# A change to a kernel

A Trainium2 kernel in Tile. Each change is traced through the code before it is run; then its result is given, and at the end why.

## The reference

~~~python
import math
import jax, jax.numpy as jnp
from jax import lax
import numpy as np
D_MODEL = 1024
BATCH = 1
SEQ = 512
DEPTH = 2
CHUNK = 64
Q_BLOCK = 128
EPS = 1e-6
ROPE_THETA = 10000.0
SB_HEAD_DIM = 64
SB_WIDTH = D_MODEL // 2
SB_HEADS = SB_WIDTH // SB_HEAD_DIM
DF_HEAD_DIM = 64
DF_WIDTH = D_MODEL - SB_WIDTH
DF_HEADS = DF_WIDTH // (2 * DF_HEAD_DIM)
MIX_WIDTH = SB_WIDTH + DF_WIDTH
PROJ_WIDTH = 3 * SB_WIDTH + 3 * DF_WIDTH
D_FF = 4 * D_MODEL
kernel_name = "hybrid_stickbreak_diffattn_sqrelu"
def rmsnorm(x, g):
    xf = x.astype(jnp.float32)
    y = xf * lax.rsqrt(jnp.mean(xf * xf, axis=-1, keepdims=True) + EPS) * g.astype(jnp.float32)
    return y.astype(x.dtype)
def rope(x, pos):
    d = x.shape[-1]
    inv = 1.0 / (ROPE_THETA ** (jnp.arange(0, d, 2, dtype=jnp.float32) / d))
    ang = pos.astype(jnp.float32)[:, None] * inv[None, :]
    ang = jnp.concatenate([ang, ang], axis=-1)
    shape = (1, x.shape[1]) + (1,) * (x.ndim - 3) + (d,)
    cos = jnp.cos(ang).reshape(shape)
    sin = jnp.sin(ang).reshape(shape)
    xf = x.astype(jnp.float32)
    x1, x2 = xf[..., : d // 2], xf[..., d // 2:]
    rot = jnp.concatenate([-x2, x1], axis=-1)
    return (xf * cos + rot * sin).astype(x.dtype)
def stick_breaking_attention(q, k, v):
    B, S, H, d = q.shape
    nb = S // Q_BLOCK
    scale = d ** -0.5
    kh = k.transpose(0, 2, 1, 3)
    vh = v.transpose(0, 2, 1, 3)
    qb = q.transpose(0, 2, 1, 3).reshape(B, H, nb, Q_BLOCK, d).transpose(2, 0, 1, 3, 4)
    kpos = jnp.arange(S)
    qpos = kpos.reshape(nb, Q_BLOCK)
    def block(args):
        qblk, qp = args
        z = jnp.einsum('bhqd,bhkd->bhqk', qblk, kh).astype(jnp.float32) * scale
        strict = kpos[None, :] < qp[:, None]
        log_beta = jax.nn.log_sigmoid(z)
        log_keep = jnp.where(strict, jax.nn.log_sigmoid(-z), 0.0)
        between = lax.cumsum(log_keep, axis=log_keep.ndim - 1, reverse=True) - log_keep
        w = jnp.where(strict, jnp.exp(log_beta + between), 0.0)
        return jnp.einsum('bhqk,bhkd->bhqd', w.astype(vh.dtype), vh)
    out = lax.map(block, (qb, qpos))
    return out.transpose(1, 0, 3, 2, 4).reshape(B, S, H * d)
def differential_attention(q, k, v, lam):
    B, S, H, _, d = q.shape
    dv = v.shape[-1]
    nb = S // Q_BLOCK
    scale = d ** -0.5
    kh = k.transpose(0, 2, 3, 1, 4)
    vh = v.transpose(0, 2, 1, 3)
    qb = q.transpose(0, 2, 3, 1, 4).reshape(B, H, 2, nb, Q_BLOCK, d).transpose(3, 0, 1, 2, 4, 5)
    kchunk = jnp.arange(S) // CHUNK
    qpos = jnp.arange(S).reshape(nb, Q_BLOCK)
    neg = jnp.finfo(jnp.float32).min
    def block(args):
        qblk, qp = args
        s = jnp.einsum('bhmqd,bhmkd->bhmqk', qblk, kh).astype(jnp.float32) * scale
        allowed = kchunk[None, :] <= (qp // CHUNK)[:, None]
        p = jax.nn.softmax(jnp.where(allowed, s, neg), axis=-1)
        attn = p[:, :, 0] - lam * p[:, :, 1]
        return jnp.einsum('bhqk,bhkd->bhqd', attn.astype(vh.dtype), vh)
    out = lax.map(block, (qb, qpos))
    return out.transpose(1, 0, 3, 2, 4).reshape(B, S, H, dv)
def setup_inputs(seed: int = 0) -> dict:
    key = jax.random.key(seed)
    ks = jax.random.split(key, 14)
    f32 = jnp.float32
    out_scale = (2.0 * DEPTH) ** -0.5
    x = jax.random.normal(ks[0], (BATCH, SEQ, D_MODEL), f32)
    w_in = jax.random.normal(ks[1], (DEPTH, D_MODEL, PROJ_WIDTH), f32) * D_MODEL ** -0.5
    w_o = jax.random.normal(ks[2], (DEPTH, MIX_WIDTH, D_MODEL), f32) * (MIX_WIDTH ** -0.5) * out_scale
    attn_norm = 1.0 + 0.02 * jax.random.normal(ks[3], (DEPTH, D_MODEL), f32)
    subln_norm = 1.0 + 0.02 * jax.random.normal(ks[4], (DEPTH, 2 * DF_HEAD_DIM), f32)
    lam_q1 = 0.1 * jax.random.normal(ks[5], (DEPTH, DF_HEAD_DIM), f32)
    lam_k1 = 0.1 * jax.random.normal(ks[6], (DEPTH, DF_HEAD_DIM), f32)
    lam_q2 = 0.1 * jax.random.normal(ks[7], (DEPTH, DF_HEAD_DIM), f32)
    lam_k2 = 0.1 * jax.random.normal(ks[8], (DEPTH, DF_HEAD_DIM), f32)
    mlp_norm = 1.0 + 0.02 * jax.random.normal(ks[9], (DEPTH, D_MODEL), f32)
    w_ff1 = jax.random.normal(ks[10], (DEPTH, D_MODEL, D_FF), f32) * D_MODEL ** -0.5
    w_ff2 = jax.random.normal(ks[11], (DEPTH, D_FF, D_MODEL), f32) * (D_FF ** -0.5) * out_scale
    final_norm = 1.0 + 0.02 * jax.random.normal(ks[12], (D_MODEL,), f32)
    return {"x": x, "w_in": w_in, "w_o": w_o, "attn_norm": attn_norm,
            "subln_norm": subln_norm, "lam_q1": lam_q1, "lam_k1": lam_k1,
            "lam_q2": lam_q2, "lam_k2": lam_k2, "mlp_norm": mlp_norm,
            "w_ff1": w_ff1, "w_ff2": w_ff2, "final_norm": final_norm}
def reference(x, w_in, w_o, attn_norm, subln_norm, lam_q1, lam_k1, lam_q2, lam_k2,
              mlp_norm, w_ff1, w_ff2, final_norm):
    B, S, _ = x.shape
    pos = jnp.arange(S)
    splits = np.cumsum([SB_WIDTH, SB_WIDTH, SB_WIDTH, DF_WIDTH, DF_WIDTH]).tolist()
    for l in range(DEPTH):
        h = rmsnorm(x, attn_norm[l])
        proj = jnp.einsum('bsd,de->bse', h, w_in[l])
        sb_q, sb_k, sb_v, df_q, df_k, df_v = jnp.split(proj, splits, axis=-1)
        sb_out = stick_breaking_attention(
            sb_q.reshape(B, S, SB_HEADS, SB_HEAD_DIM),
            sb_k.reshape(B, S, SB_HEADS, SB_HEAD_DIM),
            sb_v.reshape(B, S, SB_HEADS, SB_HEAD_DIM))
        lambda_init = 0.8 - 0.6 * math.exp(-0.3 * l)
        lam = (jnp.exp(jnp.sum(lam_q1[l].astype(jnp.float32) * lam_k1[l].astype(jnp.float32)))
               - jnp.exp(jnp.sum(lam_q2[l].astype(jnp.float32) * lam_k2[l].astype(jnp.float32)))
               + lambda_init)
        dq = rope(df_q.reshape(B, S, DF_HEADS, 2, DF_HEAD_DIM), pos)
        dk = rope(df_k.reshape(B, S, DF_HEADS, 2, DF_HEAD_DIM), pos)
        dvv = df_v.reshape(B, S, DF_HEADS, 2 * DF_HEAD_DIM)
        df_heads = differential_attention(dq, dk, dvv, lam)
        df_out = (rmsnorm(df_heads, subln_norm[l]) * (1.0 - lambda_init)).reshape(B, S, DF_WIDTH)
        mixed = jnp.concatenate([sb_out, df_out.astype(sb_out.dtype)], axis=-1)
        x = x + jnp.einsum('bse,ed->bsd', mixed, w_o[l])
        h = rmsnorm(x, mlp_norm[l])
        u = jnp.square(jax.nn.relu(jnp.einsum('bsd,df->bsf', h, w_ff1[l])))
        x = x + jnp.einsum('bsf,fd->bsd', u, w_ff2[l])
    return rmsnorm(x, final_norm)
_drawn_inputs = setup_inputs
def setup_inputs(seed=0):
    import zlib
    import numpy as np
    out = dict(_drawn_inputs(seed))
    spreads = {}
    factors = {'attn_norm': 4.3, 'subln_norm': 8.0, 'mlp_norm': 3.566, 'final_norm': 2.888}
    for name, (base, spread) in spreads.items():
        noise = np.random.default_rng([zlib.crc32(name.encode()), seed]).standard_normal(out[name].shape)
        drawn = base * np.exp(spread * noise) if base else spread * noise
        out[name] = __import__('jax').numpy.asarray(drawn.astype(out[name].dtype))
    for name, factor in factors.items():
        out[name] = (out[name] * factor).astype(out[name].dtype)
    return out
~~~

## The kernel

This version passes the check below. Parts that the changes do not touch are left out, as marked.

~~~python
import math
from contextlib import ExitStack
import concourse.bass as bass
import concourse.tile as tile
from concourse import mybir
from concourse.masks import make_identity
from concourse._compat import with_exitstack
F32 = mybir.dt.float32
F32R = mybir.dt.float32r
BF16 = mybir.dt.bfloat16
AF = mybir.ActivationFunctionType
ALU = mybir.AluOpType
AX = mybir.AxisListType
PSUM = bass.MemoryType.PSUM
P = 128
S = 512
D = 1024
L = 2
FF = 4096
KC = D // P
FC = FF // P
GROUPS = 4
GP = FC // GROUPS // 2
EPS = 1e-6
SCALE = 0.125
NEG = -1.0e30
MMC = 0.000422
ORDER = ("d0", "w0", "d1", "d2", "d3", "w2", "s0", "u0", "s1", "s2", "s3", "u2")
LAG2, LAG3, KSB = 2, 3, 8
MTB = 1
TB = 6
WARM = 8
RA, RB = (24, 26), (32, 31)
MAN = ()
_CTX = {}
DLY_R, DLY_D, DLY_S, DLY_Q = 3.5, 10.2, 9.0, 6.0
TAIL, ATT, DENSE, CAP = 6.0, 53.0, 145.0, 0.1
FORMS = ("11", "x3", "x2", "21", "x1", "x4", "22")
FORMS2 = ("11", "x3", "21", "x2", "x1", "x4", "22")
SIDE = {"11": 0, "x4": 1, "21": 2, "x1": 3, "x3": 4, "x2": 5, "22": 6}
HOME = {"11": 0, "x1": 0, "x3": 1, "x2": 1, "x4": 1, "22": 2, "21": 2}
CHAIN = {"11": "X", "x2": "X", "x1": "X", "22": "X", "x3": "V", "x4": "V", "21": "Y"}
SUMS = {"11": (1, 0), "x3": (0, 1), "x2": (0, 0), "21": (1, 0), "x1": (0, 1), "x4": (0, 0), "22": (1, 1)}
QUADS = ("11", "12", "22", "21")
SBQ, SBK, SBV, DFQ, DFK, DFV = (i * 512 for i in range(6))
def _unit_list():
    units = []
    def qk(l, cq, ck, b):
        units.append(("p", l, cq + b * P))
        units.append(("p", l, ck + b * P))
    for l in range(L):
        for item in ORDER:
# ... lines 53 to 58 left out
            else:
                for half in range(2):
                    units.append(("v", l, (SBV if item[0] == "u" else DFV) + b * P, half))
        for half in (1, 0):
            for j in range(4):
                units.append(("o", l, half, j))
        for g in range(GROUPS):
            if g == 0:
                units.extend(("1", l, f) for f in range(2 * GP))
            else:
                units.extend(("s", l, g, j, form) for j in range(2) for form in FORMS)
            for form in FORMS2:
                for c in range(GP // 2):
                    units.append(("f", l, g, form, c))
    return units
_UNITS = _unit_list()
_INDEX = {u: i for i, u in enumerate(_UNITS)}
_RING = [i for i, u in enumerate(_UNITS) if u[0] not in "fs"]
_SLOT = {u: n for n, u in enumerate(_RING)}
_QUAD = [(l, g, q, c) for l in range(L) for g in range(GROUPS) for c in range(GP // 2) for q in QUADS]
_FIRST = [(l, g, j, q) for l in range(L) for g in range(1, GROUPS) for j in range(2) for q in QUADS]
class _Weights:
    def __init__(self, nc, dram, rawp, splp):
        self.nc, self.dram, self.rawp = nc, dram, rawp
        self.loaded = self.split = self.used = self.turn = 0
        self.raw, self.tiles, self.home, self.then = {}, {}, {}, {}
        self.depth = 3
        self.limit = len(_RING) // L
        self.eager = False
        self.pools = [splp]
        self.owner = {}
        self.rest_of = {}
    def load(self, n):
        while self.loaded < min(n, self.limit):
            i = _RING[self.loaded]
            t = self.rawp.tile([P, 1024], F32, tag="raw", name=f"raw{i}")
            self.nc.sync.dma_start(t, self.dram[self.loaded])
            self.raw[i] = t
            self.loaded += 1
    def round(self, o, src):
        if self.eager:
            return self.nc.vector.tensor_copy(o, src)
        return self.nc.scalar.activation(o, src, AF.Copy)
    def split_part(self, i, a, b):
# ... lines 103 to 105 left out
        if i not in self.tiles:
# ... lines 107 to 109 left out
            hi = self.pools[k // 2].tile([P, 1024], F32R, tag="whi", name=f"whi{i}")
            lo = self.pools[k // 2].tile([P, 1024], F32R, tag="wlo", name=f"wlo{i}")
# ... lines 112 to 115 left out
        self.last = h, nc.vector.tensor_tensor(
            out=lo[:, a:b], in0=raw[:, a:b], in1=hi[:, a:b].bitcast(F32), op=ALU.subtract)
    def spot(self, i):
        n = 2 * len(self.pools) if _UNITS[i][0] in "1fs" else 2
        return self.turn % n if self.turn < n else 0
# ... lines 121 to 135 left out
    def next(self, kind, alone=False):
        i = self.used
        assert _UNITS[i][0] in kind
        self.used += 1
        if i > 0 and not alone:
            self.do_split(i + 2 * len(self.pools), i)
        return self.tiles.pop(i)
@with_exitstack
def trunk(ctx, tc, opened, xT, w, w2, w1, gfin, lamv, cos, sin, out):
    nc = tc.nc
    cp = ctx.enter_context(tc.tile_pool(name="cp", bufs=1))
    wraw = ctx.enter_context(tc.tile_pool(name="wraw", bufs=3))
    wspl = ctx.enter_context(tc.tile_pool(name="wspl", bufs=2))
    ps = ctx.enter_context(tc.tile_pool(name="ps", bufs=2, space=PSUM))
    dp = ctx.enter_context(tc.tile_pool(name="dp", bufs=1, space=bass.MemoryType.DRAM))
    banks = {"t": 2, "mm": 2, "s": 3, "o": 1}
    turn = [0]
    ring = [0]
    def bank(tag, name):
        if tag == "any":
            tag = ("mm", "s", "s", "mm", "s")[turn[0] % 5]
            turn[0] += 1
        ring[0] += tag == "s"
        return ps.tile([P, 512], F32, tag=tag, name=name, bufs=banks[tag])
    if MAN:
        ctx.enter_context(tc.manual_schedule(engines={getattr(mybir.EngineType, e) for e in MAN}))
    W = _Weights(nc, w, wraw, wspl)
    cp.tile([P, 32], F32, tag="lead", name="lead")
    begin = cp.tile([P, 192], F32, tag="begin", name="begin")
    g_all, W.first = begin[:, 0:64], begin[:, 64:192]
    x = cp.tile([P, KC, S], F32, tag="x", name="x")
    h_hi = cp.tile([P, KC, S], F32R, tag="h_hi", name="h_hi")
    h_lo = cp.tile([P, KC, S], F32R, tag="h_lo", name="h_lo")
    norms = cp.tile([P, 2, S], F32, tag="norms", name="norms")
    ssq, rbc = norms[:, 0, :], norms[:, 1, :]
    waves = cp.tile([P, 2, S], F32, tag="waves", name="waves")
    cos_t, sin_t = waves[:, 0, :], waves[:, 1, :]
    edge = cp.tile([P, S], F32, tag="edge", name="edge")
    ident = edge[:, 384:512]
    lam_sm = cp.tile([P, L, 2], F32, tag="lamsm", name="lam_sm")
    lam_ex = cp.tile([P, L, 2], F32, tag="lamex", name="lam_ex")
    raws = [wraw.tile([P, 1024], F32, tag="raw", name=f"raw{i}") for i in range(2)]
# ... lines 178 to 188 left out
    mhalf = cp.tile([P, 4], F32, tag="mhalf", name="mhalf")
    nc.vector.memset(mhalf, -0.5)
    nc.gpsimd.memset(edge[:, 0:384], 0.0)
    prime = cp.tile([P, 1], F32, tag="prime", name="prime")
# ... lines 193 to 197 left out
    def gcol(which, l, c):
        i = {"attn": l * 8, "mlp": 16 + l * 8, "final": 32, "sub": 40 + l}[which] + c
        return g_all[:, i : i + 1]
    nlam = cp.tile([P, L], F32, tag="nlam", name="nlam")
    gsub = cp.tile([P, L], F32, tag="gsub", name="gsub")
    rcol = cp.tile([P, 4], F32, tag="rcol", name="rcol")
    ms = cp.tile([P, 4], F32, tag="ms", name="ms")
    mean = cp.tile([P, 4], F32, tag="mean", name="mean")
    r2 = cp.tile([P, 4], F32, tag="r2", name="r2")
    fin = cp.tile([P, 24], F32, tag="fin", name="fin")
    cp.tile([P, 24], F32, tag="trail", name="trail")
    def split(hi, lo, src):
        a = nc.scalar.activation(hi, src, AF.Copy)
        nc.vector.tensor_tensor(out=lo, in0=src, in1=hi.bitcast(F32), op=ALU.subtract)
        return a
    def split_less(hi, lo, src):
        a = nc.scalar.activation(hi, src, AF.Copy, scale=-1.0)
        nc.vector.scalar_tensor_tensor(
            out=lo, in0=src, scalar=-1.0, in1=hi.bitcast(F32), op0=ALU.mult, op1=ALU.subtract)
        return a
    def make_h(c, g):
        a = nc.scalar.activation(h_hi[:, c, :], x[:, c, :], AF.Copy, scale=g)
        return a, nc.vector.scalar_tensor_tensor(
            out=h_lo[:, c, :], in0=x[:, c, :], scalar=g, in1=h_hi[:, c, :].bitcast(F32),
            op0=ALU.mult, op1=ALU.subtract)
    def add_sq(c, first, sqt, eng=nc.gpsimd):
        if first:
            return nc.scalar.activation(ssq, x[:, c, :], AF.Square), None
        sq = sqt("sq")
        s = nc.scalar.activation(sq, x[:, c, :], AF.Square)
        return s, eng.tensor_tensor(out=ssq, in0=ssq, in1=sq, op=ALU.add)
    def behind(a, b):
        tc.add_manual_dep(a.ins, b.ins.name, mybir.DependencyInfo(
            mybir.DependencyClass.NoSync, mybir.DependencyReason.DATA), reason="order")
# ... lines 232 to 245 left out
    def rms_square(src, name):
        pt = bank("t", "rs_" + name)
        for j in range(4):
            nc.tensor.transpose(pt[:, j * P : (j + 1) * P], src[:, j * P : (j + 1) * P], ident)
        nc.vector.tensor_reduce(out=mean, in_=pt.rearrange("p (j f) -> p j f", j=4), axis=AX.X, op=ALU.add)
        nc.vector.tensor_scalar(out=mean, in0=mean, scalar1=1.0 / D, scalar2=EPS, op0=ALU.mult, op1=ALU.add)
        nc.vector.reciprocal(r2, mean)
    def rms_b(bc, name, col, tag="t"):
        pt = bank(tag, "rb_" + name)
        for j in range(4):
            nc.tensor.transpose(pt[:, j * P : (j + 1) * P], col[:, j : j + 1].to_broadcast([P, P]), ident)
        nc.scalar.copy(bc, pt)
    def three(pt, a, b, first, last, goes_on=False):
        ah, al = a
        bh, bl = b
        nc.tensor.matmul(pt, ah, bh, start=first, stop=False, skip_group_check=goes_on)
        nc.tensor.matmul(pt, ah, bl, start=False, stop=False, skip_group_check=goes_on)
        nc.tensor.matmul(pt, al, bh, start=False, stop=last, skip_group_check=goes_on)
    def hpair(c):
        return h_hi[:, c, :], h_lo[:, c, :]
    def wpair(u, c, n=P):
        return u[0][:, c * n : (c + 1) * n], u[1][:, c * n : (c + 1) * n]
    def block(name, tag="mm"):
        pt = bank(tag, name)
        u = W.next("px" if name[0] == "p" else "1")
        for c in range(KC):
            three(pt, wpair(u, c), hpair(c), c == 0, c == KC - 1)
            yield pt if c == KC - 1 else None
    def constants(a2):
        nc.sync.dma_start(cos_t, cos)
        nc.sync.dma_start(sin_t, sin)
        lam_in = a2.tile([P, L * 4 * 64], F32, tag="t", name="lam_in", bufs=TB)
        nc.sync.dma_start(lam_in, lamv.partition_broadcast(P))
        lam4 = lam_in.rearrange("p (l j d) -> p l j d", l=L, j=4)
        lam_pr = a2.tile([P, L, 2, 128], F32, tag="t", name="lam_pr", bufs=TB)[:, :, :, 0:64]
# ... lines 281 to 291 left out
    for l in range(L):
        with ExitStack() as actx:
            am = actx.enter_context(tc.tile_pool(name=f"am{l}", bufs=1))
            ap_ = actx.enter_context(tc.tile_pool(name=f"at{l}", bufs=1))
            a2 = actx.enter_context(tc.tile_pool(name=f"a2{l}", bufs=2))
            a3 = actx.enter_context(tc.tile_pool(name=f"a3{l}", bufs=2))
            md_hi = am.tile([P, 4, S], F32R, tag="mdh", name=f"mdh{l}")
            md_lo = ap_.tile([P, 4, S], F32R, tag="mdl", name=f"mdl{l}")
            vs = ap_.tile([P, 4, 8, P], F32R, tag="vs", name=f"vs{l}")
            vd_hi = ap_.tile([P, 4, 512], F32R, tag="vdh", name=f"vdh{l}")
            vd_lo = ap_.tile([P, 4, 512], F32R, tag="vdl", name=f"vdl{l}")
            ms_hi, ms_lo = vd_hi, vd_lo
            xh, xl = (ap_.tile([P, 896], F32R, tag=f"x{n}", name=f"x{n}{l}") for n in "hl")
            zh, zl = (ap_.tile([P, 512], F32R, tag=f"z{n}", name=f"z{n}{l}") for n in "hl")
            nc.gpsimd.memset(zh[:, 0:128].bitcast(F32), 0.0)
            nc.gpsimd.memset(zl[:, 0:128].bitcast(F32), 0.0)
            def tt(name):
                return a2.tile([P, S], F32, tag="t", name=name, bufs=TB)
            def parts(name):
                return a2.tile([P, 2, 2, S], F32R, tag="hl", name=name)
# ... lines 312 to 402 left out
            def defer(delay, fn):
                later.append((clock[0] + delay, fn))
                later.sort(key=lambda e: e[0])
            def stack_tiles(kind, b, which):
                nm = f"{l}{kind}{b}{which}"
                out = [a2.tile([P, 2, S], F32R, tag="st" + which, name="st" + nm)]
                if which == "k":
                    out.append(a2.tile([P, 2, S], F32R, tag="kl", name="kl" + nm))
                stacks[(kind, b, which)] = out
                return out
            def move(dst, src):
                nc.sync.dma_start(dst.bitcast(F32), src.bitcast(F32))
# ... lines 415 to 423 left out
                def stack():
                    st = stack_tiles(kind, b, which)
                    for m in range(2):
                        r = slice(64 * m, 64 * m + 64)
                        if which == "q":
                            move(st[0][:, m, :], hl[r, :, :])
                        else:
                            for half in range(2):
                                move(st[half][:, m, :], hl[r, half, :].unsqueeze(1).to_broadcast([64, 2, S]))
# ... lines 433 to 463 left out
            def scores(pt, st, m, i):
                wd = P * (i + 1)
                wp = max(wd, 256)
                q = st["q"][0]
                k, kl = st["k"]
                qs = slice(i * P, (i + 1) * P)
                nc.tensor.matmul(pt[:, 0:wp], q[:, m, qs], k[:, m, 0:wp], start=True, stop=False)
                nc.tensor.matmul(pt[:, 0:wp], q[:, m, qs], kl[:, m, 0:wp], start=False, stop=True)
            def s1_sb(u):
# ... lines 473 to 475 left out
                for i in (2 * half, 2 * half + 1):
# ... lines 477 to 480 left out
                    keep = a2.tile([P, S], F32, tag="ks", name="keep" + nm, bufs=KSB)
                    sig = a2.tile([P, S], F32, tag="ks", name="sig" + nm, bufs=KSB)
                    C = a3.tile([P, S + 1], F32, tag="C", name="C" + nm)
# ... lines 484 to 492 left out
            def s1_df(u):
# ... lines 494 to 496 left out
                if half == 0:
                    tops[b] = a3.tile([P, 4], F32, tag="top", name=f"top{l}{b}", bufs=3)
                top = tops[b]
                for i in (2 * half, 2 * half + 1):
                    wd = P * (i + 1)
                    nm = f"{l}d{b}{i}"
                    sm = a3.tile([P, 5], F32, tag="sm", name="sm" + nm, bufs=4)
# ... lines 504 to 506 left out
                    for m in range(2):
                        pt = bank("s", f"S{nm}{m}") if both is None else both[:, 256 * m : 256 * m + 256]
                        scores(pt, st, m, i)
                        p = a2.tile([P, S], F32, tag="ks", name=f"p{nm}{m}", bufs=KSB)
# ... lines 511 to 539 left out
            def table(fn, last):
                a = nc.scalar.activation(prime, mhalf[:, 0:1], fn)
                behind(a, last)
# ... lines 543 to 560 left out
            def s3(u, parts_):
# ... lines 562 to 584 left out
                if half == 1:
                    o = heads.pop(key)
                    if kind == "s":
                        if m == 0:
                            heads[("mt", b)] = a2.tile([P, S], F32, tag="mt", name=f"mt{l}{b}", bufs=MTB)
# ... lines 590 to 595 left out
                    else:
                        os_ = a2.tile([P, S], F32, tag="mt", name=f"os{l}{b}", bufs=MTB)
# ... lines 598 to 600 left out
                        rc = a3.tile([P, 4], F32, tag="rc", name=f"rc{l}{b}")
# ... lines 602 to 613 left out
            def ok(key):
                return ready.get(key, 1e9) <= clock[0]
            late = []
            def start_norm():
                b, os_, sqo, rc = late[0]
                floor = a3.tile([P, 4], F32, tag="floor", name=f"floor{l}{b}")
                nc.vector.scalar_tensor_tensor(
                    out=floor, in0=tops[b], scalar=EPS, in1=tops[b], op0=ALU.mult, op1=ALU.mult)
                rms_a(sqo, 1.0 / P, rc, f"d{l}{b}", floor)
                return 0.43
            def finish():
                b, os_, _, rc = late.pop(0)
                rb = tt(f"rb{l}{b}")
                rms_b(rb, f"d{l}{b}", rc, "s")
                nc.gpsimd.tensor_mul(os_, os_, rb)
                split(md_hi[:, b, :], md_lo[:, b, :], os_)
                return 0.43
            def behind_scores(i, stage):
                n = len(units)
                u = units[i - LAG3] if 0 <= i - LAG3 < n else None
                if u and u["half"] == 1:
                    yield from values(u, (0, 1))
                also = {1: start_norm, 2: finish}.get(stage)
                if 0 <= i - LAG2 < n:
                    yield from s2(units[i - LAG2], also)
                elif also:
                    yield also()
                if u:
                    yield from values(u, (2, 3) if u["half"] else (0,))
            def values(u, parts_):
                while not ok(("v" + u["kind"], u["b"])):
                    yield 0
                yield from s3(u, parts_)
# ... lines 647 to 705 left out
                def walk(name, kind, b, which):
                    tag = "s" if step in (16, 32) else "mm"
                    if kind in "wu":
                        for _ in values_of(kind, b, ("s", "s") if step == 16 else ("mm", "mm")):
                            yield None
                    else:
                        yield from block(name, tag)
# ... lines 713 to 759 left out
        with ExitStack() as fctx:
            fe = fctx.enter_context(tc.tile_pool(name=f"fe{l}", bufs=1))
            fp = fctx.enter_context(tc.tile_pool(name=f"ff{l}", bufs=1))
            f2 = fctx.enter_context(tc.tile_pool(name=f"f2{l}", bufs=2))
            last = l == L - 1
            y = {q: (fe if q == (0, 0) else fp).tile([P, 2, 512], F32, tag=f"y{q[0]}{q[1]}", name=f"y{q[0]}{q[1]}_{l}")
                 for q in ((0, 0), (1, 0), (0, 1), (1, 1))}
            def quad(g, q, c):
                return w2[((l * GROUPS + g) * GP // 2 + c) * len(QUADS) + QUADS.index(q)]
            kept = {(k, c): fp.tile([P, 1024], F32, tag=f"q{k}{c}", name=f"q{k}{c}_{l}")
                    for k in range(3) for c in range(GP // 2) if (k, c) != (2, 1)}
            kept[(2, 1)] = waves.rearrange("p a t -> p (a t)")
            sides = [[fp.tile([P, 7, 2, 256], F32R, tag=f"A{n}{j}", name=f"A{n}{j}_{l}") for n in "hl"] for j in range(2)]
            hx = [fp.tile([P, 3, 4, 256], F32R, tag=f"hx{n}", name=f"hx{n}_{l}") for n in "hl"]
            def fetch(g, form, c):
                t = W.raw[_INDEX[("f", l, g, form, c)]] = kept[(HOME[form], c)]
                nc.sync.dma_start(t, quad(g, "12" if form == "x3" else form, c))
                if form == "x3":
                    nc.gpsimd.dma_start(t, quad(g, "22", c), accum_op=ALU.add)
            def grow(g, form, q, c):
                t = W.raw[_INDEX[("f", l, g, form, c)]] = kept[(HOME[form], c)]
                if q == form:
                    nc.sync.dma_start(t, quad(g, q, c))
                else:
                    nc.gpsimd.dma_start(t, quad(g, q, c), accum_op=ALU.add)
            def on_chip(g, c):
                t = W.raw[_INDEX[("f", l, g, "x4", c)]] = kept[(1, c)]
                nc.vector.tensor_tensor(out=t, in0=t, in1=kept[(2, c)], op=ALU.add)
            def then(unit, fn, *args):
                W.then.setdefault(_INDEX[unit], []).append(lambda: fn(*args))
            groups = [(g, j) for g in range(1, GROUPS) for j in range(2)]
            spots = {"d": kept[(2, 1)], "e": norms.rearrange("p a t -> p (a t)")}
            serves = {"a": ("11", "x2"), "b": ("x1",), "c": ("22",), "d": ("21", "x4"), "e": ("x3",)}
            def bring(n, role):
                if n == len(groups):
                    return
                if role not in spots:
                    spots[role] = wraw.tile([P, 1024], F32, tag="raw", name=f"first_{role}{l}")
                g, j = groups[n]
                quads = {"a": ("11",), "b": ("12",), "c": ("22",), "d": ("21",), "e": ("12", "22")}[role]
                for q in quads:
                    at = w1[_FIRST.index((l, g, j, q))]
                    if q == quads[0]:
                        nc.sync.dma_start(spots[role], at)
                    else:
                        nc.gpsimd.dma_start(spots[role], at, accum_op=ALU.add)
                for form in serves[role]:
                    W.raw[_INDEX[("s", l, g, j, form)]] = spots[role]
            def add(to, by):
                nc.vector.tensor_tensor(out=spots[to], in0=spots[to], in1=spots[by], op=ALU.add)
            def skip():
                W.turn = (W.turn + 1) % 4
            def let_load():
                W.limit += len(_RING) // L if not last else 0
                W.load(W.loaded + W.depth)
            for k in (1, 2):
                then(("1", l, k), skip)
            for k, role in ((5, "a"), (6, "b"), (7, "c")):
                then(("1", l, k), bring, 0, role)
            then(("f", l, 0, "x2", 1), bring, 0, "e")
            for n, (g, j) in enumerate(groups):
                then(("s", l, g, j, "x3"), add, "b", "a")
                then(("s", l, g, j, "x3"), add, "a", "e")
                then(("s", l, g, j, "x3"), bring, n + 1, "e")
                then(("s", l, g, j, "21"), add, "d", "a")
                then(("s", l, g, j, "21"), bring, n + 1, "a")
                then(("s", l, g, j, "x1"), bring, n + 1, "b")
                then(("s", l, g, j, "22"), bring, n + 1, "c")
                if j == 0:
                    then(("f", l, g - 1, "22", 1), bring, n, "d")
# ... lines 830 to 836 left out
            for g in range(GROUPS):
                for c in range(GP // 2):
                    then(("f", l, g, "11", c), grow, g, "x1", "12", c)
                    then(("f", l, g, "x3", c), grow, g, "x2", "11", c)
                    then(("f", l, g, "x2", c), on_chip, g, c)
                    then(("f", l, g, "x2", c), grow, g, "22", "22", c)
                    if g + 1 < GROUPS:
                        then(("f", l, g, "x1", c), fetch, g + 1, "11", c)
                        then(("f", l, g, "x4", c), fetch, g + 1, "x3", c)
                        if c == 0:
                            then(("f", l, g, "22", c), fetch, g + 1, "21", c)
            for c in range(GP // 2):
                fetch(0, "11", c)
            W.pools.append(f2)
            if not last:
                park = dp.tile([KC, P, S], F32, tag="park", name="park")
                for c in range(KC):
                    nc.sync.dma_start(park[c], x[:, c, :])
            def tt2(out, a, b, op):
                return nc.vector.tensor_tensor(out=out, in0=a, in1=b, op=op)
            def evict_whole(pt, k):
                pair, which = k // 2, k % 2
                F = spots["de"[pair % 2]].rearrange("p (a t) -> p a t", a=4)
                hi, lo = (e[:, :, pair % 2, :] for e in sides[pair // 2])
                t = F[:, 2 * which : 2 * which + 2, :].rearrange("p a t -> p (a t)")
                nc.scalar.activation(t, pt, AF.Relu)
                nc.scalar.activation(t, t, AF.Square)
                if which == 0:
                    split(hi[:, 0, :], lo[:, 0, :], F[:, 1, :])
                    return
                split(hi[:, 1:3, :], lo[:, 1:3, :], F[:, 2:4, :])
                tt2(F[:, 1, :], F[:, 1, :], F[:, 0, :], ALU.subtract)
                tt2(F[:, 0, :], F[:, 2, :], F[:, 0, :], ALU.subtract)
                tt2(F[:, 2, :], F[:, 2, :], F[:, 1, :], ALU.add)
                tt2(F[:, 3, :], F[:, 2, :], F[:, 3, :], ALU.subtract)
                split(hi[:, 3:5, :], lo[:, 3:5, :], F[:, 0:2, :])
                split_less(hi[:, 5, :], lo[:, 5, :], F[:, 2, :])
                split(hi[:, 6, :], lo[:, 6, :], F[:, 3, :])
            ta, tb_, tc_ = (kept[k].rearrange("p (a t) -> p a t", a=4) for k in ((1, 0), (1, 1), (2, 0)))
            early, late_ = slice(0, 256), slice(256, 512)
            h_forms = {"11": [e[:, 0:4, late_] for e in (h_hi, h_lo)], "x4": [e[:, 4:8, early] for e in (h_hi, h_lo)],
                       "21": [e[:, 4:8, late_] for e in (h_hi, h_lo)], "x1": [e[:, 0:4, early] for e in (h_hi, h_lo)],
                       "x3": [e[:, 0] for e in hx], "x2": [e[:, 1] for e in hx], "22": [e[:, 2] for e in hx]}
            def scaled(out, c0, half, other, op):
                for c in range(4):
                    nc.vector.scalar_tensor_tensor(
                        out=out[:, c, :], in0=x[:, c0 + c, half], scalar=gcol("mlp", l, c0 + c), in1=other[:, c, :],
                        op0=ALU.mult, op1=op)
            def h_form(k):
                if k == 1:
                    for c in range(4):
                        nc.scalar.activation(ta[:, c, :], x[:, c, early], AF.Copy, scale=gcol("mlp", l, c))
                    scaled(tb_, 0, late_, ta, ALU.subtract)
                elif k == 2:
                    scaled(tc_, 4, early, ta, ALU.subtract)
                    split(*h_forms["x3"], tb_)
                elif k == 3:
                    scaled(ta, 0, late_, tc_, ALU.add)
                elif k == 4:
                    scaled(tb_, 4, late_, ta, ALU.subtract)
                    split_less(*h_forms["x2"], ta)
                elif k == 5:
                    split_less(*h_forms["22"], tb_)
                elif k == 6:
                    for c in range(GP // 2):
                        fetch(0, "x3", c)
                elif k == 7:
                    split(*h_forms["x1"], tc_)
                    for c in range(GP // 2):
                        fetch(0, "21", c)
            def temp(k, name):
                if k == 3:
                    return bank("o", name)
                while ring[0] % 3 != k:
                    bank("s", "skip")
                return bank("s", name)
            def chunk(j, k):
                return x[:, ((4, 5, 6, 7), (4, 5, 0, 1))[j][k], :]
            def quad_group(g, j, banks_):
                nm = f"{l}{g}{j}"
                X, V, Y = (temp(k, f"{n}{nm}") for k, n in zip(banks_, "XVY"))
                sx, v3 = x[:, 2, :], x[:, 3, :]
                F = [chunk(j, k) for k in range(4)]
                both = x[:, 4:8, :].rearrange("p (a b) t -> p a b t", b=2)[:, :, 0, :]
                if j:
                    both = x.rearrange("p (a b) t -> p a b t", b=4)[:, :, 0, :]
                hi, lo = ([e[:, k, :, :].rearrange("p a t -> p (a t)") for k in range(7)] for e in sides[j])
                for form in FORMS:
                    u = W.next("s")
                    to = {"x3": V, "x4": V, "21": Y}.get(form, X)
                    h = h_forms[form]
                    for pr in range(2):
                        for c in range(4):
                            at = 512 * pr + P * c
                            three(to[:, 256 * pr : 256 * pr + 256], (u[0][:, at : at + P], u[1][:, at : at + P]),
                                  (h[0][:, c, :], h[1][:, c, :]),
                                  form in ("11", "x3") and pr == c == 0, pr == 1 and c == 3, True)
                    if form == "11":
                        nc.scalar.copy(Y, X)
                    elif form == "x3":
                        nc.scalar.copy(v3, V)
                    elif form == "x2":
                        nc.scalar.copy(sx, X)
                    elif form == "21":
                        nc.scalar.activation(F[1], Y, AF.Relu)
                        nc.scalar.activation(F[1], F[1], AF.Square)
                        split(hi[0], lo[0], F[1])
                    elif form == "x1":
                        nc.vector.scalar_tensor_tensor(
                            out=F[2], in0=X, scalar=-1.0, in1=v3, op0=ALU.mult, op1=ALU.subtract)
                    elif form == "x4":
                        tt2(F[0], V, sx, ALU.add)
                        nc.scalar.activation(both, both, AF.Relu)
                        nc.scalar.activation(both, both, AF.Square)
                        split(hi[1], lo[1], F[2])
                        tt2(F[1], F[1], F[0], ALU.subtract)
                        tt2(F[0], F[2], F[0], ALU.subtract)
                        tt2(F[2], F[2], F[1], ALU.add)
                        split(sides[j][0][:, 3:5, :, :].rearrange("p k a t -> p (k a t)"),
                              sides[j][1][:, 3:5, :, :].rearrange("p k a t -> p (k a t)"),
                              x[:, 4:6, :].rearrange("p c t -> p (c t)"))
                    else:
                        nc.scalar.activation(F[3], X, AF.Relu, scale=-1.0)
                        nc.scalar.activation(F[3], F[3], AF.Square)
                    if j and form in ("11", "x3", "x2"):
                        rest_of_forms(0, {"11": "21", "x3": "x2", "x2": "22"}[form])
            def rest_of_forms(j, form):
                F = [chunk(j, k) for k in range(4)]
                hi, lo = ([e[:, k, :, :].rearrange("p a t -> p (a t)") for k in range(7)] for e in sides[j])
                if form == "21":
                    split(hi[2], lo[2], F[3])
                elif form == "x2":
                    split_less(hi[5], lo[5], F[2])
                elif form == "22":
                    tt2(F[3], F[2], F[3], ALU.subtract)
                    split(hi[6], lo[6], F[3])
            fresh = set() if last else set(y)
            def place(tb, j):
                return y[(tb // 2, j)][:, tb % 2, :]
            def gather(quad, banks_, rs=(0, 1)):
                steps = []
                for r in rs:
                    tb = 2 * quad[0] + r
                    o, by = place(tb, quad[1]), r2[:, tb : tb + 1]
                    if quad in fresh:
                        steps.append(nc.scalar.activation(o, banks_[r], AF.Copy, scale=by))
                    else:
                        steps.append(nc.vector.scalar_tensor_tensor(
                            out=o, in0=banks_[r], scalar=by, in1=o, op0=ALU.mult, op1=ALU.add))
                if 1 in rs:
                    fresh.discard(quad)
                return steps
            def forth(tb, j):
                pt = bank("t", f"xT{tb}{j}")
                for k in range(4):
                    nc.tensor.transpose(pt[:, k * P : (k + 1) * P], x[:, 4 * j + k, tb * P : (tb + 1) * P], ident)
                nc.scalar.activation(place(tb, j), pt, AF.Copy, scale=-1.0 if j else 1.0)
            columns, rests = {}, []
            def back(c):
                pt = bank("t", f"yT{l}{c}")
                for tb in range(4):
                    nc.tensor.transpose(pt[:, tb * P : (tb + 1) * P], place(tb, c // 4)[:, c % 4 * P : (c % 4 + 1) * P], ident)
                columns[c] = nc.vector.tensor_tensor(
                    out=x[:, c, :], in0=x[:, c, :], in1=pt, op=ALU.add if c < 4 else ALU.subtract)
                return make_h(c, gcol("attn", l + 1, c))
            def square(tb, j):
                return nc.scalar.activation(
                    ft(f"junk{tb}{j}"), place(tb, j), AF.Square, accum_out=fin[:, 4 * tb + 4 + j : 4 * tb + 5 + j])
# ... lines 1005 to 1018 left out
            def store_last(bank_):
                o = place(3, 1)
                done = store(3, 0, True)
                for n in range(2):
                    cols = slice(256 * n, 256 * n + 256)
                    nc.vector.scalar_tensor_tensor(
                        out=o[:, cols], in0=bank_[:, 0:256] if n else o[:, cols],
                        scalar=fin[:, 19:20], in1=x[:, 0, 0:256] if n else gf[1][:, cols], op0=ALU.mult, op1=ALU.mult)
                    nc.sync.dma_start(out[3, :, 512 + 256 * n : 768 + 256 * n], o[:, cols])
                return done
            def root(tb):
                m = [fin[:, 4 * tb + 4 + n : 4 * tb + 5 + n] for n in range(4)]
                s = nc.vector.tensor_scalar(
                    out=m[2], in0=m[0], scalar1=m[1], scalar2=D * EPS, op0=ALU.add, op1=ALU.add)
                nc.gpsimd.tensor_tensor(out=m[3], in0=m[2], in1=mhalf[:, 0:1], op=ALU.pow)
                return s
            def weigh(tb, j):
                o = place(tb, j)
                return nc.vector.tensor_mul(o, o, gf[j])
            def store(tb, j, weighed):
                o = place(tb, j)
                r = fin[:, 4 * tb + 7 : 4 * tb + 8]
                if weighed:
                    done = nc.scalar.activation(o, o, AF.Copy, scale=r)
                else:
                    done = nc.vector.scalar_tensor_tensor(
                        out=o, in0=o, scalar=r, in1=gf[j], op0=ALU.mult, op1=ALU.mult)
                (nc.scalar if (tb, j) == (3, 0) else nc.sync).dma_start(out[tb, :, 512 * j : 512 * j + 512], o)
                return done
            def in_order(*steps):
                for p, q in zip(steps[1:], steps):
                    behind(p, q)
            gf = [x[:, 2, :], x[:, 3, :]]
            def ft(name):
                n = turn[0] = turn[0] + 1
                return x[:, 4 + n % 4, :]
            for g in range(GROUPS):
                end = g == GROUPS - 1
                turn[0] = 0
                if g:
                    p_, q_, r_, s_ = r_, s_, p_, q_
                    quad_group(g, 0, (p_, q_, r_))
                    quad_group(g, 1, (s_, r_, q_))
                    rest_of_forms(1, "21")
                else:
                    for k in range(2 * GP):
                        for n, pt in enumerate(block(f"f{l}_{g}_{k}", "any")):
                            if (k, n) == (1, 0):
                                rms_square(ssq, f"m{l}")
                        evict_whole(pt, k)
                        h_form(k)
                        if last and k > 3:
                            for tb in (2 * (k % 2), 2 * (k % 2) + 1):
                                forth(tb, 1 - k // 6)
                    p_, q_, r_, s_ = ring[0] % 3, 3, (ring[0] + 1) % 3, (ring[0] + 2) % 3
                    held_on = {"Y": [bank("t", f"Y{l}{r}") for r in range(2)], "V": [bank("mm", f"V{l}{r}") for r in range(2)]}
                chains = {"X": [temp(k, f"X{l}{g}{k}") for k in (p_, q_)], **held_on}
                for form in FORMS2:
                    total, to = SUMS[form], chains[CHAIN[form]]
                    opens = form == "11" or g == 0 and form in ("x3", "21")
                    if form == "x4" and not end:
                        to = [temp(k, f"W{l}{g}{k}") for k in (r_, s_)]
                        opens = True
                    work = [(c, i, r, 0) for c in range(GP // 2) for i in range(2) for r in range(2)]
# ... lines 1083 to 1096 left out
                    for n, (c, i, r, part) in enumerate(work):
# ... lines 1098 to 1109 left out
                        if tail and last and n == 3:
# ... lines 1111 to 1115 left out
                            first.append(root(2))
                        if end and not last and form == "22" and n % 2:
                            h = back(n // 2)
                            rests.append(h[1])
                            halfway = h
                    if tail:
                        break
                    if end or form not in ("x3", "21"):
                        came = gather(total, to)
                    if g and form in ("11", "x3"):
                        rest_of_forms(1, "x2" if form == "11" else "22")
                    if end and not last and form in ("21", "x2"):
                        for c in range(4 * (form == "x2"), 4 * (form == "x2") + 4):
                            nc.sync.dma_start(x[:, c, :], park[c])
                    if end and last and form == "x3":
                        for c in range(2):
                            nc.sync.dma_start(gf[c], gfin[512 * c : 512 * c + 512].partition_broadcast(P))
                    if end and last and form == "x2":
                        in_order(
                            W.last[0], nc.scalar.activation(gf[0], gf[0], AF.Copy, scale=math.sqrt(D)),
# ... lines 1136 to 1190 left out
        for pair in range(2):
# ... lines 1192 to 1214 left out
def kernel(**inputs):
# ... lines 1216 to 1223 left out
    for name, a in laid.items():
        arrays[f"in_{name}"] = a
        args.append(nc.dram_tensor(f"in_{name}", a.shape, _mybir.dt.from_np(a.dtype), kind="ExternalInput").ap())
    args.append(nc.dram_tensor("out_xT", (4, P, D), F32, kind="ExternalOutput").ap())
# ... lines 1228 to 1232 left out
~~~

## The check

Each version is built for the chip and then run in the instruction-level simulator with its race detector on. The run must end, and the outputs must be finite and agree with the reference within bounds. A version can fail by a data race, a semaphore race, a deadlock, NaN or inf, wrong values, a read of memory that it has not written, or a refusal by the build. The simulator fills memory that was never written with NaN and refuses most reads of bytes that still belong to an earlier tile. Tile gives a tile its slot at its first write; tiles of one tag take their slots in the order in which the code first writes them, while other ready work may be reordered; a deadlock over slots is found when the kernel is built.

## Change 1, to the kernel above

~~~diff
--- before.py
+++ after.py
@@ -64,9 +64,8 @@
                 units.append(("o", l, half, j))
         for g in range(GROUPS):
             if g == 0:
-                units.extend(("1", l, f) for f in range(2 * GP))
-            else:
-                units.extend(("s", l, g, j, form) for j in range(2) for form in FORMS)
+                units.extend(("1", l, f) for f in range(GP))
+            units.extend(("s", l, g, j, form) for j in range(g == 0, 2) for form in FORMS)
             for form in FORMS2:
                 for c in range(GP // 2):
                     units.append(("f", l, g, form, c))
@@ -76,7 +75,7 @@
 _RING = [i for i, u in enumerate(_UNITS) if u[0] not in "fs"]
 _SLOT = {u: n for n, u in enumerate(_RING)}
 _QUAD = [(l, g, q, c) for l in range(L) for g in range(GROUPS) for c in range(GP // 2) for q in QUADS]
-_FIRST = [(l, g, j, q) for l in range(L) for g in range(1, GROUPS) for j in range(2) for q in QUADS]
+_FIRST = [(l, g, j, q) for l in range(L) for g in range(GROUPS) for j in range(g == 0, 2) for q in QUADS]
 class _Weights:
     def __init__(self, nc, dram, rawp, splp):
         self.nc, self.dram, self.rawp = nc, dram, rawp
@@ -787,7 +786,7 @@
                 nc.vector.tensor_tensor(out=t, in0=t, in1=kept[(2, c)], op=ALU.add)
             def then(unit, fn, *args):
                 W.then.setdefault(_INDEX[unit], []).append(lambda: fn(*args))
-            groups = [(g, j) for g in range(1, GROUPS) for j in range(2)]
+            groups = [(g, j) for g in range(GROUPS) for j in range(g == 0, 2)]
             spots = {"d": kept[(2, 1)], "e": norms.rearrange("p a t -> p (a t)")}
             serves = {"a": ("11", "x2"), "b": ("x1",), "c": ("22",), "d": ("21", "x4"), "e": ("x3",)}
             def bring(n, role):
@@ -812,11 +811,10 @@
             def let_load():
                 W.limit += len(_RING) // L if not last else 0
                 W.load(W.loaded + W.depth)
-            for k in (1, 2):
+            bring(0, "d")
+            for k, role in ((1, "a"), (2, "b"), (3, "c")):
                 then(("1", l, k), skip)
-            for k, role in ((5, "a"), (6, "b"), (7, "c")):
                 then(("1", l, k), bring, 0, role)
-            then(("f", l, 0, "x2", 1), bring, 0, "e")
             for n, (g, j) in enumerate(groups):
                 then(("s", l, g, j, "x3"), add, "b", "a")
                 then(("s", l, g, j, "x3"), add, "a", "e")
@@ -845,8 +843,6 @@
                         then(("f", l, g, "x4", c), fetch, g + 1, "x3", c)
                         if c == 0:
                             then(("f", l, g, "22", c), fetch, g + 1, "21", c)
-            for c in range(GP // 2):
-                fetch(0, "11", c)
             W.pools.append(f2)
             if not last:
                 park = dp.tile([KC, P, S], F32, tag="park", name="park")
@@ -856,7 +852,7 @@
                 return nc.vector.tensor_tensor(out=out, in0=a, in1=b, op=op)
             def evict_whole(pt, k):
                 pair, which = k // 2, k % 2
-                F = spots["de"[pair % 2]].rearrange("p (a t) -> p a t", a=4)
+                F = kept[(0, pair)].rearrange("p (a t) -> p a t", a=4)
                 hi, lo = (e[:, :, pair % 2, :] for e in sides[pair // 2])
                 t = F[:, 2 * which : 2 * which + 2, :].rearrange("p a t -> p (a t)")
                 nc.scalar.activation(t, pt, AF.Relu)
@@ -883,27 +879,20 @@
                         out=out[:, c, :], in0=x[:, c0 + c, half], scalar=gcol("mlp", l, c0 + c), in1=other[:, c, :],
                         op0=ALU.mult, op1=op)
             def h_form(k):
-                if k == 1:
+                if k == 0:
                     for c in range(4):
                         nc.scalar.activation(ta[:, c, :], x[:, c, early], AF.Copy, scale=gcol("mlp", l, c))
                     scaled(tb_, 0, late_, ta, ALU.subtract)
+                    scaled(tc_, 4, early, ta, ALU.subtract)
+                elif k == 1:
+                    split(*h_forms["x3"], tb_)
+                    scaled(ta, 0, late_, tc_, ALU.add)
                 elif k == 2:
-                    scaled(tc_, 4, early, ta, ALU.subtract)
-                    split(*h_forms["x3"], tb_)
-                elif k == 3:
-                    scaled(ta, 0, late_, tc_, ALU.add)
-                elif k == 4:
                     scaled(tb_, 4, late_, ta, ALU.subtract)
                     split_less(*h_forms["x2"], ta)
-                elif k == 5:
+                else:
                     split_less(*h_forms["22"], tb_)
-                elif k == 6:
-                    for c in range(GP // 2):
-                        fetch(0, "x3", c)
-                elif k == 7:
                     split(*h_forms["x1"], tc_)
-                    for c in range(GP // 2):
-                        fetch(0, "21", c)
             def temp(k, name):
                 if k == 3:
                     return bank("o", name)
@@ -958,7 +947,15 @@
                     else:
                         nc.scalar.activation(F[3], X, AF.Relu, scale=-1.0)
                         nc.scalar.activation(F[3], F[3], AF.Square)
-                    if j and form in ("11", "x3", "x2"):
+                    if (g, j) == (0, 1):
+                        n = FORMS.index(form)
+                        if n < 2 and last:
+                            for tb in (2 * n, 2 * n + 1):
+                                forth(tb, 1)
+                        if n == 1:
+                            for f_, c in (("11", 0), ("11", 1), ("x3", 0), ("x3", 1), ("21", 0)):
+                                fetch(0, f_, c)
+                    elif j and form in ("11", "x3", "x2"):
                         rest_of_forms(0, {"11": "21", "x3": "x2", "x2": "22"}[form])
             def rest_of_forms(j, form):
                 F = [chunk(j, k) for k in range(4)]
@@ -1061,16 +1058,19 @@
                     quad_group(g, 1, (s_, r_, q_))
                     rest_of_forms(1, "21")
                 else:
-                    for k in range(2 * GP):
+                    for k in range(GP):
                         for n, pt in enumerate(block(f"f{l}_{g}_{k}", "any")):
                             if (k, n) == (1, 0):
                                 rms_square(ssq, f"m{l}")
+                                bring(0, "e")
                         evict_whole(pt, k)
                         h_form(k)
-                        if last and k > 3:
-                            for tb in (2 * (k % 2), 2 * (k % 2) + 1):
-                                forth(tb, 1 - k // 6)
-                    p_, q_, r_, s_ = ring[0] % 3, 3, (ring[0] + 1) % 3, (ring[0] + 2) % 3
+                        if last and k > 1:
+                            for tb in (2 * k - 4, 2 * k - 3):
+                                forth(tb, 0)
+                    p_, q_, r_, s_ = (ring[0] + 2) % 3, (ring[0] + 1) % 3, 3, ring[0] % 3
+                    quad_group(0, 1, (s_, r_, q_))
+                    rest_of_forms(1, "21")
                     held_on = {"Y": [bank("t", f"Y{l}{r}") for r in range(2)], "V": [bank("mm", f"V{l}{r}") for r in range(2)]}
                 chains = {"X": [temp(k, f"X{l}{g}{k}") for k in (p_, q_)], **held_on}
                 for form in FORMS2:
@@ -1122,7 +1122,7 @@
                         break
                     if end or form not in ("x3", "21"):
                         came = gather(total, to)
-                    if g and form in ("11", "x3"):
+                    if form in ("11", "x3"):
                         rest_of_forms(1, "x2" if form == "11" else "22")
                     if end and not last and form in ("21", "x2"):
                         for c in range(4 * (form == "x2"), 4 * (form == "x2") + 4):
~~~

### Trace

1. Hunks in order.
 - `_unit_list`: group 0 now has `GP` = 4 units "1", then seven "s" units with j = 1.
 - `_FIRST`, `groups`: both gain (0, 1) as first entry.
 - Bring schedule: `bring(0, "d")` at once into `waves`. Roles a, b, c follow units 1, 2, 3 (tag "raw", 3 slots), and there are three `skip` calls instead of two.
 - The early `fetch(0, "11", c)` is removed.
 - `evict_whole`: scratch moves from `spots["de"]` to `kept[(0, pair)]`.
 - `h_form`: seven stages are compressed into k = 0..3.
 - `quad_group`: for (0, 1), `forth(tb, 1)` and five fetches are added, with no `rest_of_forms(0, ...)`.
 - Group 0 loop: 4 blocks, `bring(0, "e")`, new p_, q_, r_, s_, then `quad_group(0, 1, ...)` and `rest_of_forms(1, "21")`.
 - `rest_of_forms` after "11" and "x3" now also runs for g = 0.

2. Unit positions, counted from ("1", l, 0): "1" takes 0..3, "s" 4..10 in order 11, x3, x2, 21, x1, x4, 22, then f "11" 11 and 12, "x3" 13 and 14, "21" 15 and 16. `next` calls `do_split(i + 4, i)` with two pools. Is the bound exclusive? In the old code f "x3" c0 was unit 10 and was fetched in `h_form(6)`, after `next(6)` had called `do_split(10)`. A plain inclusive bound would have needed its raw tile too early, so the passing code fits an exclusive bound.

3. Is each raw named before its split? At `next(1)` the bound is 5, so unit 4 ("s" 11) is the furthest; its raw "a" was named when unit 1 was split. The "x3" raw "e" is named at yield (k, n) = (1, 0), before `next(2)`, the first call whose bound allows unit 5. Roles b and c come with units 2 and 3, and "d" from the start. f "11" (unit 11) is first reached at `next(8)`; its fetch follows the use of unit 5. f "x3" and "21" c0 are named at the same place.

4. f ("21", 1) is no longer fetched by the printed group 0 code. `kept[(2, 1)]` is also spot "d", and for later groups only c == 0 is fetched by the printed `then(("f", l, g, "22", c), fetch, g + 1, "21", c)`. The c = 1 fetch must therefore sit in the omitted lines 830 to 836, directly after the `if j == 0:` inside the loop over `groups`. If it is keyed on (g, j = 1), it now covers g = 0. If it is keyed on a fixed range from 1, the build would miss a key. Those lines are not shown. The explicit `bring(0, "d")` replaces the `j == 0` trigger that (0, 1) lacks.

5. Raw slots. Three slots hold units 1, 2, 3; a follows the split of 1, b of 2, c of 3. The old code did this with 5, 6, 7, which were likewise the last three ring units. `W.limit` is `len(_RING) // L`, so no fourth load competes. The relation to the last loads is the same.

6. Third `skip`. It shifts `turn` modulo 4 and so selects a pool for later splits. Could a pool with two slots deadlock? For its slot a split waits for the release of an earlier unit in its pool, and of the splits that unit's matmuls need only earlier ones. No backward edge arises, so the rotation affects waiting time. The remaining bookkeeping in `do_split` is omitted.

7. Spots d and e. `waves` is overwritten while cos and sin are done for this layer in code order; the old `evict_whole(0)` overwrote it too. `norms` holds `ssq`: `rms_square(ssq, ...)` is emitted immediately before `bring(0, "e")`, so the DMA orders behind its transposes. Previously `evict_whole(2)` overwrote the same tile at the next block. The accumulating DMA overlaps its first DMA's bytes in program order, and Tile puts the wait there.

8. `evict_whole`: pair is 0 or 1, so F is `kept[(0, 0)]`, then `kept[(0, 1)]`, and only `sides[0]` is written, all seven forms. Do ta, tb_, tc_ collide? They are (1,0), (1,1), (2,0), disjoint. The fetches into all five tiles come after "x3" of the quad group, later than every reader.

9. `h_form` values. k = 0: ta = g·x(0:4, early), tb_ = late − ta, tc_ = x(4:8, early) − ta. k = 1: "x3" is split from tb_ first, then ta = late + tc_. k = 2: tb_ = x(4:8, late) − ta, "x2" = −ta. k = 3: "22" = −tb_, "x1" = tc_. This is the old sequence. All x reads end at k = 2, before the quad group overwrites x.

10. Last layer, x into y. k = 2 and 3 run `forth(0..3, 0)`, reading x[0..3]. In the quad group, "11" runs `forth(0, 1)` and `forth(1, 1)`, and "x3" runs tb = 2 and 3, reading x[4..7]. Writes before that: v3 = x[3] in "x3", already transposed. x[2] is written at "x2", x[5] at "21", x[0] at "x1". No read of a changed x remains. In the other layer all eight x chunks are parked in DRAM before the loop.

11. PSUM slots. Let a = `ring[0]` % 3 after the blocks. Tags are mm, s, s, mm, so the two s blocks used a+1 and a+2. Then p = a+2, q = a+1, r = 3, s = a. The group takes X = a, V = "o", Y = a+1 without a skip. X and V open with start=True, but Y is seeded by `nc.scalar.copy(Y, X)` and then accumulated with start False. The Trainium skill's PSUM page says ScalarE writes leave `has_written` alone, so Y's bits must already be set on all 512 columns. Slot a+1 last held block k = 1, whose matmuls covered 512 columns, so the sum adds to the seed. A slot merely left by attention could have been partly clear; that one, a, goes to X.

12. Later banks: g1 is (3, a, a+2, a+1), g2 (a+2, a+1, 3, a), g3 (3, a, a+2, a+1). Y for j = 0 is a+2, 3, a+2, each a former full X chain; for j = 1 it is q, which held V of j = 0. `forth` uses tag "t" before the held Y chains take both "t" slots. At the end group, "o" now carries an X chain; the printed end code asks only for "t". Lines 1083 to 1109 are omitted.

13. Forms of `sides[1]` in g = 0. 0, 1, 3, 4 come from the quad group, 2 from `rest_of_forms(1, "21")`, 5 after f "11", 6 after f "x3". The f order is 11 (0), x3 (4), 21 (2), x2 (5), x1 (3), x4 (1), 22 (6), so each is written before its read. The new branch correctly leaves `sides[0]` alone, since the chunks of j = 0 hold no activations there.

14. Weighing. No new SBUF tile is added, and every new operand form is one already used for g ≥ 1. `_layout` is omitted; `_FIRST` and `_UNITS` are index lists it can follow. The riskiest new access is the accumulation onto the seeded Y in group 0, closed by block k = 1's full write of slot a+1. The residual risk is a build error from a trigger in lines 830 to 836 for ("21", 1), or a layout tied to the old group set. The forecast is a pass.

Verdict before the run: it passes the check (chance of passing: 77 in 100).

### Result

The version passed the check. It also gave the right result on a Trainium2 chip.

## Why change 1 passed

A near version produced NaN or inf:

~~~text
NonfiniteError: dt.float32@y10_1_8522_set:[[1024, 128], [1, 512]]_acted has 102 nonfinite elements, 0.1556396484375%
~~~

From that version to this one:

~~~diff
--- before.py
+++ after.py
@@ -816,5 +816,4 @@
                 then(("1", l, k), skip)
                 then(("1", l, k), bring, 0, role)
-            then(("1", l, 2), bring, 0, "e")
             for n, (g, j) in enumerate(groups):
                 then(("s", l, g, j, "x3"), add, "b", "a")
@@ -1064,4 +1063,5 @@
                             if (k, n) == (1, 0):
                                 rms_square(ssq, f"m{l}")
+                                bring(0, "e")
                         evict_whole(pt, k)
                         h_form(k)
~~~

The fragile place is spot "e", which is `norms`, the tile whose first half is `ssq`. `rms_square(ssq, ...)` reads it at `(k, n) == (1, 0)`, and `bring(0, "e")` overwrites it by DMA. The code decides the case: Tile orders these accesses as the program emits them. In the passing version the read is emitted one line before the DMA, so the DMA must wait for the transposes. The raw is still named in time, because unit "x3" (5) cannot be reached by the split before `next(2)`.

The near version hung the same call on unit ("1", l, 2) with `then`. By the exclusive bound, `next` of unit 0 or 1 splits that unit. `block` calls `next(1)` before its first yield, so the DMA was emitted before `rms_square`. Every access was properly ordered, but the transposes read MLP weights from `w1` in place of sums of squares.

The mean of such weights has either sign and can lie near zero. Its `reciprocal` into `r2` is then wrong or huge, and `gather` scales y by it. The message reports 102 nonfinite elements in `y10_1`, a layer 1 y tile. The message does not show the path from `r2` to that tile; a value growing until it overflows is likely. `do_split`, where the trigger fires, is left out.

The trace in hindsight. The forecast was right. Step 7 decided it: "`rms_square(ssq, ...)` is emitted immediately before `bring(0, "e")`"; step 3 supplied the other bound, unit 5 at `next(2)`. Step 14 ranked the seeded Y in slot a+1 as riskiest, while the near version broke at `norms`; the check of Y in step 11 holds. Steps 2 and 3 inferred the exclusive bound of the omitted `do_split`, step 4 left the fetch of ("21", 1) to omitted lines, and step 6 reasoned past omitted bookkeeping. The pass settles that the trigger builds and the layout fits, and the chip gave the right result too.

To carry over. When a prefetch into a reused tile is moved earlier, place the emission of its trigger, including split lookahead, against the last read of the tile's old contents. Tile's ordering then protects that read only if it is emitted first.
